# Gated convolution and RWKV-style mixing, then a top-4 expert layer

A Trainium2 kernel in raw Bass, and a series of changes to it. Each change is traced through the code, then its result is given.

The kernel projects 256 normalised tokens in blocks of weight columns. It then runs a chunked recurrent mixer over four head groups (`bt`) and two token chunks (`c`), and merges the result into `Y` for the output product. After a residual add and a norm, the tensor engine transposes `HN` and computes router logits, and the vector engine picks four of 32 experts per token. A loop over rounds and experts gathers up to 64 tokens per expert and adds the gated results into `ps[0]` to `ps[3]`. The tensor, vector, scalar, GpSimd and sync engines each run their own program, and counting semaphores such as `merged`, `wout_done`, `dve_h`, `pe_h` and `sel_ready` order every shared buffer and PSUM bank.

## The inputs

The reference program's inputs, by name, type and shape:

~~~text
x: float32 [1, 256, 1024]
norm_mix_g: float32 [1, 1024]
w_in: float32 [1, 1024, 8480]
conv_w: float32 [1, 3, 1024]
shift_mu: float32 [1, 3360]
decay_w0: float32 [1, 1024]
decay_w2: float32 [1, 64, 1024]
iclr_a0: float32 [1, 1024]
iclr_a2: float32 [1, 64, 1024]
gate_g2: float32 [1, 160, 1024]
k_k: float32 [1, 1024]
k_a: float32 [1, 1024]
r_k: float32 [1, 16, 64]
ln_x_g: float32 [1, 1024]
ln_x_b: float32 [1, 1024]
w_out: float32 [1, 1024, 1024]
norm_ffn_g: float32 [1, 1024]
router_w: float32 [1, 1024, 32]
router_b: float32 [1, 32]
exp_w1: float32 [1, 32, 1024, 2048]
exp_b1: float32 [1, 32, 2048]
exp_w2: float32 [1, 32, 1024, 1024]
exp_b2: float32 [1, 32, 1024]
norm_final_g: float32 [1024]
~~~

## The kernel

This version passes the check below. Parts that the changes do not touch are left out, as marked.

~~~python
from contextlib import ExitStack
import numpy as np
import concourse.bass as bass
from concourse import mybir
ALU = mybir.AluOpType
ACT = mybir.ActivationFunctionType
F32 = mybir.dt.float32
BF16 = mybir.dt.bfloat16
I32 = mybir.dt.int32
U32 = mybir.dt.uint32
AX_X = mybir.AxisListType.X
P = 128
T = 256
D = 1024
TT = T // P
KT = D // P
HEAD = 64
E = 32
TOP = 4
CAP = 64
NORM_EPS, GN_EPS = 1e-5, 64e-5
ALPHA, LIMIT = 1.702, 7.0
KAPPA = float(np.exp(-0.5))
FAR = 1.0e4
COL_GB, COL_GC, COL_XIN = 0, D, 2 * D
COL_R, COL_K, COL_V = 3 * D, 4 * D, 5 * D
COL_LORA = 6 * D
LORA = 288
COL_GATE_CONV = COL_LORA + LORA
COL_GATE_RWKV = COL_GATE_CONV + D
CHUNK = 512
CONSTS = ["ident", "above", "above_eq", "below", "below16", "above16", "pair16", "pair32",
          "head_ones", "ones", "slot", "expert", "pick"]
C_AT = {n: i * P for i, n in enumerate(CONSTS)}
PARAMS = [("norm_mix_g", 8), ("mu_r", 8), ("mu_k", 8), ("mu_v", 8), ("mu_lora", 3), ("w0", 8), ("a0", 8),
# ... lines 36 to 40 left out
NPAR = _n
def constants():
    p, f = np.arange(P)[:, None], np.arange(P)[None, :]
    pair = lambda b: (p // (2 * b) == f // (2 * b)) & (p // b % 2 == 0) & (f // b % 2 == 1)
    same16 = p // 16 == f // 16
    m = {
        "ident": p == f, "above": f > p, "above_eq": f >= p, "below": f < p,
        "below16": (f < p) & same16, "above16": (f > p) & same16,
        "pair16": pair(16), "pair32": pair(32),
        "head_ones": p // HEAD == f // HEAD, "ones": p == p + 0 * f,
        "slot": f % CAP + 0 * p, "expert": f % E + 0 * p, "pick": (p % E == f % E) & (p < 3 * E),
    }
    return np.concatenate([np.asarray(m[n], np.float32) for n in CONSTS], axis=1)
def build(nc, x, w_in, w_out, norm_ffn_g, norm_final_g, w2, a2, g2, router_w, router_b,
          exp_w1, exp_b1, exp_w2, exp_b2, params, consts, out):
    with ExitStack() as ctx:
        def sb(name, shape, dt=F32):
            return ctx.enter_context(nc.sbuf_tensor(name, shape, dt))
        def sem(name):
            return ctx.enter_context(nc.semaphore(name))
# ... lines 61 to 67 left out
        Y = SW
# ... lines 69 to 81 left out
        C = lambda n, w=P: cst[:, C_AT[n]:C_AT[n] + w]
        pc = lambda n, m, h=P: par[0:h, P_AT[n] + m:P_AT[n] + m + 1]
        ps = [ctx.enter_context(nc.psum_tensor(f"ps{i}", [P, 512], F32)) for i in range(8)]
# ... lines 85 to 160 left out
        NIN = len(stream)
        stream += [(w_out, 0, CHUNK), (w_out, CHUNK, CHUNK)]
        def chunk(n):
            s = 2 * (n % 3)
            return ring[:, s:s + 2, :].rearrange("p s c -> p (s c)").rearrange("p (k c) -> p k c", k=KT)
        def chunk_in(n):
            return slot_in[2 * (n % 3)], 16 * (n // 3 + 1)
# ... lines 168 to 170 left out
        N_SHIFT = 27
        def blocks_until(n):
            last = max(i for i, blk in enumerate(blocks) if blk[0] == n)
            return last + 1 + (3 * KT if last >= N_SHIFT else 0)
        NPE, ND, NA = 18, 16, 8
        def flat_ring(i):
            return ring[:, i]
        def shifted(b):
            n, _, h = blocks[b]
            if b < 3:
                return CS[0:h, b, :]
            return (Kt, R, V)[(b - 3) // 8][:, (b - 3) % 8, :]
        SLOT = [2, 3, 11, 6, 7, 8, 9, 10, 0, 1, 4, 5]
        HB = flat(i_XN).rearrange("p (t d) -> p t d", t=TT)
        HN = flat(i_CS).rearrange("p (t d) -> p t d", t=TT)
        HNT = arr(flat(i_TMP))
# ... lines 187 to 218 left out
        def _(sp):
# ... lines 220 to 234 left out
            def load_expert(e, it):
                for j in range(12):
                    sp.wait_ge(w_used, it * 12 + j + 1)
                    if j < 8:
                        src = exp_w1[0, bass.ds(e, 1), j * P:(j + 1) * P, :].rearrange("a p n -> p (a n)")
                        dst = ring[:, SLOT[j], :]
                    else:
                        src = exp_w2[0, bass.ds(e, 1), (j - 8) * 2 * P:(j - 7) * 2 * P, :].rearrange(
                            "a (s p) n -> p (a s) n", p=P)
                        dst = ring[:, SLOT[j], :].rearrange("p (s n) -> p s n", s=2)
                    sp.dma_start(dst, src).then_inc(expert_in[j], 16)
            with sp.Fori(0, E) as e:
                load_expert(e, e)
# ... lines 248 to 260 left out
        def _(pe):
# ... lines 262 to 272 left out
            def bank_free(b):
                if b < 4:
                    pe.wait_ge(xn_ready, KT)
                elif b - 4 < N_SHIFT:
                    pe.wait_ge(blk_shifted, b - 3)
                else:
                    pe.wait_ge(blk_copied, b - 3 - N_SHIFT)
            def project(b, n, c0, width):
                bank_free(b)
                s, v = chunk_in(n)
                pe.wait_ge(s, v)
                for k in range(KT):
                    last = mm(ps[b % 4][0:width, 0:T], chunk(n)[:, k, c0:c0 + width], XN[:, k, :],
                              start=k == 0, stop=k == KT - 1)
                last.then_inc(blk_done, 1)
            def head_sums(src, banks):
                for i, b in enumerate(banks):
                    last = mm(ps[b][:, :], C("head_ones"), src[:, 512 * i:512 * i + 512], start=True, stop=True)
                last.then_inc(pe_sum, 1)
            for b in range(N_SHIFT):
                n, c0, width = blocks[b]
                project(b, n, c0, width)
            pe.wait_ge(lora_in, 64)
            pe.wait_ge(lora_act, 3)
            b = N_SHIFT
            for kind in range(3):
                for m in range(KT):
                    bank_free(b)
                    o, cs = ps[b % 4][:, 0:T], slice(m * P, (m + 1) * P)
                    if kind == 0:
                        last = mm(o, flat(i_GB)[0:64, cs], CS[0:64, 0, :], start=True, stop=True)
                    elif kind == 1:
                        last = mm(o, flat(i_GB)[64:128, cs], CS[64:128, 0, :], start=True, stop=True)
                    else:
                        mm(o, flat(i_GB)[:, D + m * P:D + (m + 1) * P], CS[:, 1, :], start=True, stop=False)
                        last = mm(o, flat(i_XI)[0:32, cs], CS[0:32, 2, :], start=False, stop=True)
                    last.then_inc(blk_done, 1)
                    b += 1
            for i in range(N_SHIFT, len(blocks)):
# ... lines 312 to 314 left out
                if i == N_SHIFT + 7:
                    pe.wait_ge(dve_step, 1)
                    head_sums(flat(i_TMP), (4, 5, 6, 7))
                if i == N_SHIFT + 23:
                    pe.wait_ge(dve_step, 4)
                    head_sums(flat(i_BON), (4, 5, 6, 7))
            pe.wait_ge(blk_done, len(blocks) + 3 * KT)
            pe.sem_inc(w_used, 2)
            pe.wait_ge(dve_step, 5)
            pe.wait_ge(blk_copied, len(blocks) + 24 - N_SHIFT)
            for g, (src, c) in enumerate([(V, 0), (V, 1), (AA, 0), (Kt, 0)]):
                for half in range(2):
                    for i in range(4):
                        last = nc.tensor.transpose(ps[2 * g + half][:, i * P:(i + 1) * P],
                                                   src[:, 4 * half + i, c * P:(c + 1) * P], C("ident"))
                    last.then_inc(pe_tok, 1)
            pe.wait_ge(act_tok, 8)
# ... lines 332 to 335 left out
            def four(c, bank, lhs, rhs):
                for i in range(4):
                    last = mm(ps[4 * c + bank][:, i * P:(i + 1) * P], lhs(i), rhs(i), start=True, stop=True)
                return last
            def head(arr_, bt, c):
                rows, m0 = slice(64 * (bt % 2), 64 * (bt % 2) + 64), 4 * (bt // 2)
                return lambda i: arr_[rows, m0 + i, tok(c)]
            u = lambda arr_, c: (lambda i: U4(arr_[:, c, :], i))
            def first(bt, c):
                if bt:
                    pe.wait_ge(dve_l[c], bt * ND)
                    pe.wait_ge(act_l[c], bt * NA)
                four(c, 0, head(AA, bt, c), head(KK, bt, c))
                four(c, 1, head(KK, bt, c), head(AA, bt, c)).then_inc(pe_l[c], 1)
            def second(bt, c):
                if bt:
                    pe.wait_ge(y_taken[c], bt)
                    if not c:
                        pe.wait_ge(s_taken, bt)
                four(c, 2, head(Kt, bt, c), head(KK, bt, c))
                four(c, 3, head(Kt, bt, c), head(R, bt, c)).then_inc(pe_l[c], 1)
# ... lines 357 to 359 left out
            for bt in range(4):
# ... lines 361 to 367 left out
                four(0, 0, head(AA, bt, 0), head(R, bt, 0)).then_inc(pe_l[0], 1)
                second(bt, 1)
                pe.wait_ge(dve_l[1], bt * ND + 1)
                four(1, 0, head(AA, bt, 1), head(R, bt, 1)).then_inc(pe_l[1], 1)
                for c in range(2):
                    pe.wait_ge(dve_l[c], bt * ND + 5)
                    four(c, 1, u(mAT, c), u(mA, c))
                    four(c, 2, u(mA, c), u(mAT, c)).then_inc(pe_l[c], 1)
                if bt == 2:
                    for c in range(2):
                        pe.wait_ge(y_taken[c], bt)
                        pe.wait_ge(dve_l[c], bt * ND + 7)
                    head_sums(flat(i_SW)[:, 0:1024], (0, 4))
                for c in range(2):
                    pe.wait_ge(act_l[c], bt * NA + 1)
                    pe.wait_ge(dve_l[c], bt * ND + 6)
                    four(c, 3, u(mP, c), u(mE, c)).then_inc(pe_l[c], 1)
                for c in range(2):
                    pe.wait_ge(act_l[c], bt * NA + 2)
                    four(c, 1, u(mPT, c), u(mP, c))
                    four(c, 2, u(mP, c), u(mPT, c)).then_inc(pe_l[c], 1)
                for c in range(2):
                    pe.wait_ge(act_l[c], bt * NA + 3)
                    pe.wait_ge(dve_l[c], bt * ND + 8)
                    four(c, 3, u(mA, c), u(mE, c)).then_inc(pe_l[c], 1)
                if bt == 2:
                    pe.wait_ge(y_centred, 1)
                    head_sums(yt, (0, 4))
                for c in range(2):
                    pe.wait_ge(act_l[c], bt * NA + 4)
                    four(c, 1, u(mAT, c), u(mA, c)).then_inc(pe_l[c], 1)
                for c in range(2):
                    pe.wait_ge(act_l[c], bt * NA + 5)
                    pe.wait_ge(dve_l[c], bt * ND + 9)
                    four(c, 3, u(mP, c), u(mE, c)).then_inc(pe_l[c], 1)
                if bt == 2:
                    pe.wait_ge(y_var, 1)
                def product_z(c):
                    if c:
                        pe.wait_ge(s_taken, bt + 1)
                    for i in range(4):
                        z = Q4(ps[4 * c + 3], i)
                        last = mm(z, U4(mAK[:, c, :], i), vtok[:, c, hcol(i)], start=True, stop=not c)
                        if c:
                            last = mm(z, KK[rows, m0 + i, tok(1)], st[rows, m0 + i, :], start=False, stop=True)
                    last.then_inc(z_done[c], 1)
                for lv in range(3):
# ... lines 415 to 423 left out
                    for c in range(2):
                        for i in range(4):
                            if lv < 2:
                                last = mm(U4(ps[4 * c + 1], i), U4(mL[:, c, :], i), U4(mE[:, c, :], i),
                                          start=True, stop=True)
                            else:
                                last = mm(small(ps[4 * c + 1], i), mL[64:128, c, i * P:i * P + 64],
                                          mE[64:128, c, i * P + 64:i * P + 128], start=True, stop=True)
                        last.then_inc(pe_l[c], 1)
                    if lv == 2:
                        product_z(0)
                    for c in range(2):
                        pe.wait_ge(act_l[c], bt * NA + 6 + lv)
                        pe.wait_ge(dve_l[c], bt * ND + 11 + 2 * lv)
                        for i in range(4):
                            cut = U4 if lv < 2 else small
                            last = mm(cut(ps[4 * c + 2], i), cut(mPT[:, c, :], i), cut(mP[:, c, :], i),
                                      start=True, stop=True)
                        last.then_inc(pe_l[c], 1)
                def product_u(c):
                    pe.wait_ge(z_taken[c], bt + 1)
                    for i in range(4):
                        last = mm(Q4(ps[4 * c + 3], 4 + i), U4(mE[:, c, :], i), Q4(zb[:, c, :], i), start=True, stop=True)
                    last.then_inc(u_made[c], 1)
                def product_y(c):
                    pe.wait_ge(u_taken[c], bt + 1)
                    pe.wait_ge(dve_l[c], bt * ND + 16)
                    for i in range(4):
                        o = ps[4 * c + 2][rows, i * P:(i + 1) * P]
                        mm(o, Q4(ub[:, c, :], i), U4(mRB[:, c, :], i), start=True, stop=False)
                        last = mm(o, vtok[:, c, hcol(i)], U4(mRK[:, c, :], i), start=False, stop=not c)
                        if c:
                            last = mm(o, st[rows, m0 + i, :], R[rows, m0 + i, tok(1)], start=False, stop=True)
                    last.then_inc(y_made[c], 1)
                pe.wait_ge(dve_l[0], bt * ND + 16)
# ... lines 459 to 462 left out
                for i in range(4):
                    o = ps[3][rows, i * HEAD:(i + 1) * HEAD]
                    mm(o, btok[:, hcol(i)], Q4(ub[:, 0, :], i), start=True, stop=False)
                    last = mm(o, ktok[:, hcol(i)], vtok[:, 0, hcol(i)], start=False, stop=True)
                last.then_inc(s_made, 1)
                product_y(0)
                product_z(1)
                if bt < 3:
                    first(bt + 1, 1)
                pe.wait_ge(dve_l[1], bt * ND + 16)
                product_u(1)
                if bt < 3:
                    second(bt + 1, 0)
                product_y(1)
            for c in range(2):
                pe.wait_ge(y_taken[c], 4)
            pe.sem_inc(w_used, 5)
            head_sums(flat(i_SW)[:, 1024:2048], (4, 5))
            def out_product(t, half, k0, n=4):
                s, v = chunk_in(NIN + half)
                pe.wait_ge(s, v)
                for k in range(k0, k0 + n):
                    last = mm(ps[2 * t + half][:, :], Y[:, k, t * P:(t + 1) * P], chunk(NIN + half)[:, k, :],
                              start=k == 0, stop=k == KT - 1)
                return last
            pe.wait_ge(merged, 1)
            pe.wait_ge(s_taken, 4)
            out_product(0, 0, 0)
            pe.wait_ge(y_centred, 2)
            head_sums(yt, (6, 7))
            out_product(0, 1, 0)
            for half in range(2):
                out_product(1, half, 0)
            for t in range(TT):
                for k0 in (4, 6):
                    pe.wait_ge(merged, 2 + (k0 - 4) // 2)
                    for half in range(2):
                        last = out_product(t, half, k0, 2)
                last.then_inc(wout_done, 1)
            pe.wait_ge(wout_done, TT)
            pe.sem_inc(w_used, 4)
            for t in range(TT):
                pe.wait_ge(dve_h, 2 + 2 * t)
                for k in range(KT):
                    last = nc.tensor.transpose(ps[4 + 2 * t + k // 4][:, (k % 4) * P:(k % 4) * P + P],
                                               HN[:, t, k * P:(k + 1) * P], C("ident"))
                    if k % 4 == 3:
                        last.then_inc(pe_h, 1)
            pe.wait_ge(late_in, 16 * 4)
            for t in range(TT):
                pe.wait_ge(act_h, 2 + 2 * t + 2)
                for k in range(KT):
                    last = mm(ps[t][:, 0:E], HNT[:, k, t * P:(t + 1) * P], rw[:, k, :],
                              start=k == 0, stop=k == KT - 1)
                last.then_inc(pe_h, 1)
            pe.wait_ge(dve_h, 6)
            mm(ps[7][:, 0:E], C("above"), msk[:, 0, :], start=True, stop=True)
            mm(ps[7][:, E:2 * E], C("ones"), msk[:, 0, :], start=True, stop=False)
            mm(ps[7][:, E:2 * E], C("above"), msk[:, 1, :], start=False, stop=True)
            mm(ps[7][:, 2 * E:3 * E], C("ones"), msk[:, 0, :], start=True, stop=False)
            mm(ps[7][:, 2 * E:3 * E], C("ones"), msk[:, 1, :], start=False, stop=True)
            pe.wait_ge(dve_h, 7)
            for t in range(TT):
                last = nc.tensor.transpose(ps[5][0:E, t * P:(t + 1) * P], gw[:, t, 0:E], C("ident"))
            last.then_inc(pe_h, 1)
            def gather():
                for k in range(KT):
                    for t in range(TT):
                        for s in range(3):
                            last = mm(ps[6][:, k * CAP:(k + 1) * CAP], H3[:, t, s, k * P:(k + 1) * P],
                                      sel[:, t, :], start=t + s == 0, stop=t + s == 3)
                last.then_inc(gathered, 1)
            def turn_gates():
                for t in range(TT):
                    last = nc.tensor.transpose(ps[7][:, t * P:(t + 1) * P], gsel[:, t, :], C("ident"))
                last.then_inc(gate_turned, 1)
            pe.wait_ge(gates_copied, 1)
            for t in range(TT):
                for half in range(2):
                    mm(ps[2 * t + half][:, :], gwT[:, t * P:(t + 1) * P], b2s[0:E, half * 512:half * 512 + 512],
                       start=True, stop=True)
            pe.wait_ge(sel_ready, 4)
            pe.wait_ge(h3_cast, 3 * TT)
            gather()
            turn_gates()
            n_rounds = pe.value_load(rounds[0:1, 0:1], min_val=1, max_val=4)
            with pe.Fori(0, n_rounds) as r:
                with pe.Fori(0, E) as e:
                    it = r * E + e
                    pe.wait_ge(u_free, it + 1)
                    for part in range(2):
                        for half in range(2):
                            last = mm(ps[4 + part][64 * half:64 * half + 64, :], oh[:, :],
                                      b1s[0:3 * E, part * D + half * 512:part * D + half * 512 + 512],
                                      start=True, stop=False)
                    last.then_inc(b1_used, 1)
                    pe.wait_ge(xe_ready, it + 1)
# ... lines 560 to 573 left out
                    for j in range(4):
# ... lines 575 to 582 left out
                        last.then_inc(w_used, 1)
                    pe.wait_ge(sel_ready, (it + 2) * 4)
                    gather()
                    pe.wait_ge(y_ready, it + 1)
                    for t in range(TT):
                        for half in range(2):
                            last = mm(ps[2 * t + half][:, :], gts[64 * half:64 * half + 64, t * P:(t + 1) * P],
                                      yb[64 * half:64 * half + 64, :], start=False, stop=False, skip_group_check=True)
                    last.then_inc(combined, 1)
                    turn_gates()
        @block.scalar
        def _(act):
# ... lines 595 to 618 left out
            for kind, dst in enumerate((SW, AA, G, GC, XI, GB, G1, G2)):
# ... lines 620 to 634 left out
                if kind == 4:
                    act.wait_ge(dve_step, 3)
                    af(flat(i_SW), flat(i_SW), ACT.Exp, scale=-KAPPA).then_inc(act_step, 1)
                    af(flat(i_TMP), flat(i_CS), ACT.Exp, scale=-KAPPA).then_inc(act_step, 1)
                    act.wait_ge(act_step, 3)
# ... lines 640 to 645 left out
            def root(half):
                act.wait_ge(y_var, half + 1)
                af(yt, yt, ACT.Sqrt).then_inc(y_root, 1)
            act.wait_ge(dve_step, 6)
            for bt in range(4):
# ... lines 651 to 657 left out
                def take(c, k, dst, bank):
                    act.wait_ge(pe_l[c], n_pe(c, k))
                    af(dst[:, c, :], ps[4 * c + bank][:, :], ACT.Copy).then_inc(act_l[c], 1)
                def take_z(c):
                    act.wait_ge(z_done[c], bt + 1)
                    af(zb[:, c, :], ps[4 * c + 3][:, 0:4 * HEAD], ACT.Copy).then_inc(z_taken[c], 1)
# ... lines 664 to 684 left out
                        take_z(1)
                    act.wait_ge(u_made[c], bt + 1)
                    af(ub[:, c, :], ps[4 * c + 3][:, 4 * HEAD:8 * HEAD], ACT.Copy).then_inc(u_taken[c], 1)
                    act.wait_ge(y_made[c], bt + 1)
                    af(Y[rows, m0:m0 + 4, c * P:(c + 1) * P],
                       ps[4 * c + 2][rows, :].rearrange("p (m t) -> p m t", m=4), ACT.Copy).then_inc(y_taken[c], 1)
            act.wait_ge(w_used, 8)
            for t in range(TT):
                act.dma_start(HB[:, t, :], x[0, t * P:(t + 1) * P, :]).then_inc(xres_in, 16)
            act.dma_start(rw, router_w[0].rearrange("(k p) e -> p k e", p=P)).then_inc(late_in, 16)
            act.dma_start(rb, router_b[0:1, :].partition_broadcast(P)).then_inc(late_in, 16)
            root(1)
            act.wait_ge(merged, 3)
            act.dma_start(gffn, norm_ffn_g[0:1, :].partition_broadcast(P)).then_inc(gffn_in, 16)
            act.dma_start(gfin, norm_final_g.partition_broadcast(P)).then_inc(late_in, 16)
            act.dma_start(b2s[0:E, :], exp_b2[0]).then_inc(late_in, 16)
            def root_of_squares(t, src, dst, ready, n, signal):
                act.wait_ge(ready, n)
                af(HN[:, t, :], HB[:, t, :], ACT.Square, accum_out=col[:, src + t:src + t + 1]).then_inc(act_chain, 1)
                squares[0] += 1
                act.wait_ge(act_chain, squares[0])
                af(col[:, dst + t:dst + t + 1], col[:, src + t:src + t + 1], ACT.Sqrt, scale=1.0 / D,
                   bias=col[:, 30:31]).then_inc(signal, 1)
            squares = [0]
            for t in range(TT):
                root_of_squares(t, 8, 12, dve_h, 1 + 2 * t, act_h)
            def part(s_, t):
                if s_ == 0:
                    act.wait_ge(dve_h, 2 + 2 * t)
                else:
                    act.wait_ge(h3_left, 2 * (s_ - 1) + t + 1)
                af(H3[:, t, s_, :], HN[:, t, :] if s_ == 0 else h3tmp[t], ACT.Copy).then_inc(h3_cast, 1)
            for t in range(TT):
                for half in range(2):
                    act.wait_ge(pe_h, 2 * t + half + 1)
                    af(HNT[:, 4 * half:4 * half + 4, t * P:(t + 1) * P],
                       ps[4 + 2 * t + half][:, :].rearrange("p (k n) -> p k n", k=4), ACT.Copy).then_inc(act_h, 1)
                part(0, t)
            for t in range(TT):
                part(1, t)
            act.wait_ge(dve_h, 5)
            af(ge[:, :, 0:TOP], ge[:, :, 0:TOP], ACT.Exp).then_inc(act_h, 1)
            for t in range(TT):
                part(2, t)
# ... lines 729 to 741 left out
            for t in range(TT):
                root_of_squares(t, 16, 20, dve_h, 8 + t, act_h)
        @block.gpsimd
        def _(pool):
            for s_ in range(2):
                for t in range(TT):
                    pool.wait_ge(h3_cast, 2 * s_ + t + 1)
                    nc.gpsimd.tensor_tensor(h3tmp[t], HN[:, t, :] if s_ == 0 else h3tmp[t], H3[:, t, s_, :],
                                            ALU.subtract).then_inc(h3_left, 1)
        @block.vector
        def _(v):
            tt, ts, stt, cp = nc.vector.tensor_tensor, nc.vector.tensor_scalar, nc.vector.scalar_tensor_tensor, nc.vector.tensor_copy
            linked = [0]
            def link(ins):
                linked[0] += 1
                ins.then_inc(dve_chain, 1)
                v.wait_ge(dve_chain, linked[0])
            def per_feature(name, n=T):
                return par[:, P_AT[name]:P_AT[name] + KT].unsqueeze(2).to_broadcast([P, KT, n])
            def root_mean(src, dst, signal):
                ts(col[:, dst:dst + 2], col[:, src:src + 2], 1.0 / D, NORM_EPS, ALU.mult, ALU.add).then_inc(signal, 1)
            nc.vector.memset(col[:, 30:31], NORM_EPS)
            v.wait_ge(act_rms, 2)
# ... lines 765 to 777 left out
            for b in range(N_SHIFT):
# ... lines 779 to 781 left out
                o = shifted(b)
                stt(o[:, 1:T], ps[b % 4][0:h, 0:T - 1], mu, o[:, 1:T], ALU.mult, ALU.add).then_inc(blk_shifted, 1)
            v.wait_ge(blk_shifted, N_SHIFT)
            link(tt(KK, Kt, per_feature("k_k"), ALU.mult))
# ... lines 786 to 797 left out
            link(tt(SW, CS, SW, ALU.subtract))
            v.wait_ge(pe_sum, 1)
            for i in range(4):
                last = ts(flat(i_TMP)[:, 512 * i:512 * i + 512], ps[4 + i][:, :], 1e-24, None, ALU.max)
# ... lines 802 to 818 left out
            link(tt(Kt, Kt, CS, ALU.mult))
            v.wait_ge(pe_sum, 2)
            for i in range(4):
                s_ = slice(512 * i, 512 * i + 512)
# ... lines 823 to 838 left out
            def factors(step):
                if step == 0:
                    link(tt(G, G, G2, ALU.mult))
                if step == 1:
                    link(tt(BON, BON, per_feature("ln_b"), ALU.add))
                if step == 2:
                    link(tt(BON, BON, G, ALU.mult))
                if step == 3:
                    link(tt(BON, BON, XI, ALU.add))
                if step == 4:
                    link(tt(G, G, per_feature("ln_g"), ALU.mult))
                    v.sem_inc(factors_ready, 1)
# ... lines 851 to 864 left out
            ys = lambda half: flat(i_SW)[:, 1024 * half:1024 * half + 1024]
            def centre(half, banks):
                v.wait_ge(pe_sum, 3 + 2 * half)
                for i, b in enumerate(banks):
                    s_ = slice(512 * i, 512 * i + 512)
                    last = stt(ys(half)[:, s_], ps[b][:, :], -1.0 / HEAD, ys(half)[:, s_], ALU.mult, ALU.add)
                link(last)
                link(tt(yt, ys(half), ys(half), ALU.mult))
                v.sem_inc(y_centred, 1)
            def variance(half, banks):
                v.wait_ge(pe_sum, 4 + 2 * half)
                for i, b in enumerate(banks):
                    last = ts(yt[:, 512 * i:512 * i + 512], ps[b][:, :], 1.0 / HEAD, GN_EPS, ALU.mult, ALU.add)
                link(last)
                v.sem_inc(y_var, 1)
# ... lines 880 to 895 left out
            def mask_first(bt, c):
                v.wait_ge(pe_l[c], bt * NPE + 1)
                for dst, bank, name in ((mAT, 0, "above16"), (mA, 1, "below16"), (mL, 1, "below")):
                    tt(b4(dst[:, c, :]), b4(ps[4 * c + bank][:, :]), mask(name), ALU.mult).then_inc(dve_l[c], 1)
            def first_e(bt, c):
                if bt:
                    v.wait_ge(u_made[c], bt)
                v.wait_ge(dve_l[c], bt * ND + 1)
                tt(b4(mE[:, c, :]), b4(mAT[:, c, :]), mask("ident"), ALU.add).then_inc(dve_l[c], 1)
            def mask_second(bt, c):
                v.wait_ge(pe_l[c], bt * NPE + 2)
                if bt:
                    v.wait_ge(y_made[c], bt)
                tt(b4(mAK[:, c, :]), b4(ps[4 * c + 2][:, :]), mask("above"), ALU.mult).then_inc(dve_l[c], 1)
                tt(b4(mRK[:, c, :]), b4(ps[4 * c + 3][:, :]), mask("above_eq"), ALU.mult).then_inc(dve_l[c], 1)
# ... lines 911 to 914 left out
            for bt in range(4):
                q, m0 = bt % 2, 4 * (bt // 2)
                rows = slice(64 * q, 64 * q + 64)
                def at(c, k):
                    v.wait_ge(pe_l[c], bt * NPE + k)
                def done(c, ins):
                    ins.then_inc(dve_l[c], 1)
                def own(c, k):
                    v.wait_ge(dve_l[c], bt * ND + k)
# ... lines 924 to 943 left out
                for lv in range(3):
                    for c in range(2):
# ... lines 946 to 948 left out
                        else:
                            done(c, cp(b4(mP[0:64, c, :])[:, :, 0:64], b4(ps[4 * c + 1][0:64, :])[:, :, 0:64]))
                    for c in range(2):
                        at(c, 12 + 3 * lv)
                        own(c, 10 + 2 * lv)
                        if lv < 2:
                            done(c, tt(mE[:, c, :], mE[:, c, :], ps[4 * c + 2][:, :], ALU.add))
                        else:
                            done(c, cp(b4(mE[0:64, c, :])[:, :, 64:128], b4(ps[4 * c + 2][0:64, :])[:, :, 0:64]))
                    if bt == 0 and lv < 2:
                        factors(3 + lv)
# ... lines 960 to 977 left out
            for t in range(TT):
                v.wait_ge(wout_done, t + 1)
                v.wait_ge(xres_in, 16 * TT)
                for half in range(2):
                    s_ = slice(512 * half, 512 * half + 512)
                    last = tt(HB[:, t, s_], HB[:, t, s_], ps[2 * t + half][:, :], ALU.add)
                last.then_inc(dve_h, 1)
                v.wait_ge(gffn_in, 16)
                v.wait_ge(act_h, t + 1)
                link(nc.vector.reciprocal(col[:, 14 + t:15 + t], col[:, 12 + t:13 + t]))
                stt(HN[:, t, :], HB[:, t, :], col[:, 14 + t:15 + t], gffn, ALU.mult, ALU.mult).then_inc(dve_h, 1)
            for t in range(TT):
                v.wait_ge(pe_h, 5 + t)
                link(tt(lg[:, t, :], ps[t][:, 0:E], rb, ALU.add))
                link(nc.vector.max(mx[:, t, :], lg[:, t, :]))
                link(nc.vector.max_index(mi[:, t, :], mx[:, t, :], lg[:, t, :]))
            link(cp(mif[:], mi[:]))
            link(tt(ge[:, :, 0:TOP], mx[:, :, 0:TOP], mx[:, :, 0:1].to_broadcast([P, TT, TOP]), ALU.subtract))
            v.sem_inc(dve_h, 1)
            for t in range(TT):
                link(tt(hot[:, t], C("expert", E).unsqueeze(2).to_broadcast([P, E, TOP]),
                        mif[:, t, 0:TOP].unsqueeze(1).to_broadcast([P, E, TOP]), ALU.is_equal))
            link(nc.vector.tensor_reduce(msk[:], hot, AX_X, ALU.add))
            v.sem_inc(dve_h, 1)
            v.wait_ge(act_h, 7)
            link(nc.vector.tensor_reduce(cnt[:, 0:TT], ge[:, :, 0:TOP], AX_X, ALU.add))
            link(nc.vector.reciprocal(cnt[:, 2:2 + TT], cnt[:, 0:TT]))
            link(tt(ge[:, :, 0:TOP], ge[:, :, 0:TOP], cnt[:, 2:2 + TT].unsqueeze(2).to_broadcast([P, TT, TOP]), ALU.mult))
            for t in range(TT):
                link(tt(hot[:, t], hot[:, t], ge[:, t, 0:TOP].unsqueeze(1).to_broadcast([P, E, TOP]), ALU.mult))
            link(nc.vector.tensor_reduce(gw[:, :, 0:E], hot, AX_X, ALU.add))
            link(cp(gw[:, :, E:E + 1], gw[:, :, 0:1]))
            v.sem_inc(dve_h, 1)
            v.wait_ge(pe_h, 7)
            cp(gwT, ps[5][0:E, 0:T]).then_inc(gates_copied, 1)
            link(ts(rk[:, :, 0:E], msk[:], -FAR, FAR, ALU.mult, ALU.add))
            link(tt(rk[:, :, 0:E], rk[:, :, 0:E], ps[7][:, 0:2 * E].rearrange("p (t e) -> p t e", t=TT), ALU.add))
            link(ts(rk[:, :, E:E + 1], rk[:, :, 0:1], -float(CAP), None, ALU.add))
            link(nc.vector.tensor_reduce(cnt[:, 4:5], ps[7][:, 2 * E:3 * E], AX_X, ALU.max))
            link(ts(cnt[:, 5:6], cnt[:, 4:5], float(CAP), 1.0, ALU.is_gt, ALU.add))
            for n in range(2, T // CAP):
                link(stt(cnt[:, 5:6], cnt[:, 4:5], float(n * CAP), cnt[:, 5:6], ALU.is_gt, ALU.add))
            link(cp(rounds[:], cnt[:, 5:6]))
            v.sem_inc(rounds_in, 1)
            n_rounds = v.value_load(rounds[0:1, 0:1], min_val=1, max_val=4)
            v.sem_inc(u_free, 1)
            def select(e):
                tt(sel[:], C("slot", CAP).unsqueeze(1).to_broadcast([P, TT, CAP]),
                   rk[:, :, bass.ds(e, 1)].to_broadcast([P, TT, CAP]), ALU.is_equal).then_inc(sel_ready, 1)
                for t in range(TT):
                    ts(gsel[:, t, :], C("slot"), rk[:, t, bass.ds(e, 1)], gw[:, t, bass.ds(e, 1)],
                       ALU.is_equal, ALU.mult).then_inc(sel_ready, 1)
                ts(oh[:], C("ones", CAP)[0:3 * E], cst[0:3 * E, bass.ds(e + C_AT["pick"], 1)], None,
                   ALU.mult).then_inc(sel_ready, 1)
            select(0)
            with v.Fori(0, n_rounds) as r:
                with v.Fori(0, E) as e:
                    it = r * E + e
                    v.wait_ge(gate_turned, it + 1)
                    cp(gts[:, 0:T], ps[7][:, 0:T]).then_inc(gt_ready, 1)
                    v.wait_ge(w_used, it * 12 + 20)
                    ts(glu, ps[4][:, :], LIMIT, None, ALU.min).then_inc(glu_ready, 1)
                    ts(lin, ps[5][:, :], LIMIT, -LIMIT, ALU.min, ALU.max).then_inc(u_free, 1)
                    v.wait_ge(u_free, it + 2)
                    v.wait_ge(glu_ready, it + 1)
                    stt(lin, lin, 1.0, glu, ALU.add, ALU.mult).then_inc(lin_ready, 1)
                    v.wait_ge(sig_ready, it + 1)
                    v.wait_ge(lin_ready, it + 1)
                    tt(actb, lin, sig, ALU.mult).then_inc(act_ready, 1)
                    select(e + 1)
                    v.wait_ge(w_used, it * 12 + 24)
                    cp(yb, ps[7][:, :]).then_inc(y_ready, 1)
                v.wait_ge(sel_ready, (r + 1) * (4 * E) + 4)
                ts(rk[:], rk[:], -float(CAP), None, ALU.add).then_inc(round_ready, 1)
                v.wait_ge(round_ready, r + 1)
            v.wait_ge(combined, n_rounds * E)
            for t in range(TT):
                for half in range(2):
                    s_ = slice(512 * half, 512 * half + 512)
                    last = tt(HB[:, t, s_], HB[:, t, s_], ps[2 * t + half][:, :], ALU.add)
                last.then_inc(dve_h, 1)
            for t in range(TT):
                v.wait_ge(act_h, 8 + t)
                link(nc.vector.reciprocal(col[:, 22 + t:23 + t], col[:, 20 + t:21 + t]))
                stt(HB[:, t, :], HB[:, t, :], col[:, 22 + t:23 + t], gfin, ALU.mult, ALU.mult).then_inc(out_ready, 1)
_DIRECT = ["x", "w_in", "w_out", "norm_ffn_g", "norm_final_g", "decay_w2", "iclr_a2", "gate_g2", "router_w",
           "router_b", "exp_w1", "exp_b1", "exp_w2", "exp_b2"]
def kernel(**inputs):
# ... lines 1066 to 1077 left out
    args = [nc.dram_tensor(f"in_{n}", a.shape, mybir.dt.from_np(a.dtype), kind="ExternalInput").ap()
            for n, a in arrays.items()]
    args.append(nc.dram_tensor("out_0", (1, T, D), F32, kind="ExternalOutput").ap())
# ... lines 1081 to 1084 left out
~~~

## The check

Each version is built for the chip and then run in the instruction-level simulator with its race detector on. The run must end, and the outputs must be finite and agree with the reference within bounds. A version can fail by a data race (a PSUM bank conflict among them), a semaphore race, a deadlock, NaN or inf, wrong values, a read of memory that it has not written, or a refusal by the build. The simulator fills memory that was never written with NaN and refuses most reads of bytes that still belong to an earlier tile.

## Change 1, to the kernel above

~~~diff
--- before.py
+++ after.py
@@ -987,8 +987,8 @@
                 link(nc.vector.reciprocal(col[:, 14 + t:15 + t], col[:, 12 + t:13 + t]))
                 stt(HN[:, t, :], HB[:, t, :], col[:, 14 + t:15 + t], gffn, ALU.mult, ALU.mult).then_inc(dve_h, 1)
             for t in range(TT):
-                v.wait_ge(pe_h, 5 + t)
-                link(tt(lg[:, t, :], ps[t][:, 0:E], rb, ALU.add))
+                v.wait_ge(pe_h, 3 + 3 * t)
+                link(tt(lg[:, t, :], ps[0][:, t * E:(t + 1) * E], rb, ALU.add))
                 link(nc.vector.max(mx[:, t, :], lg[:, t, :]))
                 link(nc.vector.max_index(mi[:, t, :], mx[:, t, :], lg[:, t, :]))
             link(cp(mif[:], mi[:]))
@@ -1009,10 +1009,10 @@
             link(cp(gw[:, :, E:E + 1], gw[:, :, 0:1]))
             v.sem_inc(dve_h, 1)
             v.wait_ge(pe_h, 7)
-            cp(gwT, ps[5][0:E, 0:T]).then_inc(gates_copied, 1)
             link(ts(rk[:, :, 0:E], msk[:], -FAR, FAR, ALU.mult, ALU.add))
             link(tt(rk[:, :, 0:E], rk[:, :, 0:E], ps[7][:, 0:2 * E].rearrange("p (t e) -> p t e", t=TT), ALU.add))
             link(ts(rk[:, :, E:E + 1], rk[:, :, 0:1], -float(CAP), None, ALU.add))
+            link(cp(gwT, ps[5][0:E, 0:T]))
             link(nc.vector.tensor_reduce(cnt[:, 4:5], ps[7][:, 2 * E:3 * E], AX_X, ALU.max))
             link(ts(cnt[:, 5:6], cnt[:, 4:5], float(CAP), 1.0, ALU.is_gt, ALU.add))
             for n in range(2, T // CAP):
~~~

The vector engine now reads both tiles' logits from columns of ps[0] at pe_h 3 + 3 * t, and the gwT copy moves later and signals dve_chain through link. Two things are to be checked: whether ps[0][:, t * E:(t + 1) * E] holds tile t's logits at that pe_h count, and whether the tensor engine's wait for gates_copied at 1 is still satisfied.

In the transposes, `if k % 4 == 3:` raises `pe_h` twice per tile, so counts 1 and 2 belong to tile 0 and counts 3 and 4 to tile 1. Only then come the logits, `mm(ps[t][:, 0:E], ...)`, which raise 5 for `ps[0]` and 6 for `ps[1]`. At t = 0 the vector engine now waits for 3, which says that four transposes into `ps[6]` are finished. The eight products into `ps[0]` are not covered by that count, so its `tt` read of `ps[0]` and their writes are unordered. The PSUM page of the Trainium skill calls a TensorE write beside a VectorE read of one bank and quadrant a hardware error. At t = 1 the count 6 suffices, but tile 1's logits lie in `ps[1]`, not in columns 32 to 63 of `ps[0]`.

The removed copy carried `.then_inc(gates_copied, 1)`, while `link` raises only `dve_chain`. The tensor engine's `pe.wait_ge(gates_copied, 1)` has lost the increment it counted, a second fault. Both engines reach the logits before that point, so the race on `ps[0]` is met first.

Verdict: it fails with a data race.

Result: the version failed with a data race.

~~~text
PsumBankConflict: PSUM bank conflict (core 0): DVE READ(ps0) and the earlier PE WRITE(ps0) both use PSUM bank 0, partitions 0-31, and nothing orders them: the earlier instruction is PE instruction #1584 and engine DVE is only synchronized with PE instructions through #1572. Two engines may not access one 2048-byte PSUM bank within the same 32-partition quadrant at the same time, reads included and whether or not their bytes overlap (here partitions 0-127 on PE and 0-127 on DVE): the bank is one single-ported RAM per partition and the hardware does not arbitrate. On trn2 the NEFF runs to completion and NRT reports TRAINIUM_NC_ERROR_TYPE_PSUM_COLLISION (NRT_EXEC_COMPLETED_WITH_ERR, code 1004), a colliding read can return corrupted data and a colliding Activation or DVE write is mostly dropped; measured for every pairing of a PE write, an Activation read or write and a DVE read or write in one block, clean across quadrants and across banks. Order the two with a semaphore wait, or put them on different banks. (neuron-cc's scheduler fences such pairs, in a pass concourse does not run; Tile serializes the accesses to each PSUM bank.)
[cut]
~~~

## Change 2, to the kernel above

~~~diff
--- before.py
+++ after.py
@@ -536,15 +536,14 @@
                 for t in range(TT):
                     last = nc.tensor.transpose(ps[7][:, t * P:(t + 1) * P], gsel[:, t, :], C("ident"))
                 last.then_inc(gate_turned, 1)
-            pe.wait_ge(gates_copied, 1)
-            for t in range(TT):
-                for half in range(2):
-                    mm(ps[2 * t + half][:, :], gwT[:, t * P:(t + 1) * P], b2s[0:E, half * 512:half * 512 + 512],
-                       start=True, stop=True)
             pe.wait_ge(sel_ready, 4)
             pe.wait_ge(h3_cast, 3 * TT)
             gather()
             turn_gates()
+            for t in range(TT):
+                for half in range(2):
+                    mm(ps[2 * t + half][:, :], gwT[:, t * P:(t + 1) * P], b2s[0:E, half * 512:half * 512 + 512],
+                       start=True, stop=True)
             n_rounds = pe.value_load(rounds[0:1, 0:1], min_val=1, max_val=4)
             with pe.Fori(0, n_rounds) as r:
                 with pe.Fori(0, E) as e:
~~~

The products of gwT and b2s into ps[0] to ps[3] move behind gather and turn_gates, and the tensor engine's wait for gates_copied is removed. Two things are to be checked: whether the remaining waits order the vector engine's copy into gwT before these products read it, and whether these start=True products write ps[0] to ps[3] before the loop accumulates there with start=False.

`select(0)` raises `sel_ready` once for `sel`, twice for `gsel` and once for `oh`, so `pe.wait_ge(sel_ready, 4)` needs all four of its instructions. In the vector program `cp(gwT, ps[5][0:E, 0:T])` stands before them, with eight linked instructions between, from the first `ts` on `rk` to `cp(rounds[:], cnt[:, 5:6])`. Each `link` waits for its instruction to complete. The Trainium skill's PSUM page makes the VectorE queue strict FIFO, and its VectorE page measures that one intervening instruction already removes a stale read. The copy is therefore finished at count 4. The same wait follows the linked reads of `ps[0]` and `ps[1]` for the logits, and `b2s` is covered by the earlier `pe.wait_ge(late_in, 16 * 4)`.

`gather()` writes `ps[6]` and `turn_gates()` writes `ps[7]`, so neither touches `ps[0]` to `ps[3]`. The four `start=True` products fill those banks over 128 partitions and 512 columns, and they precede both `pe.Fori` loops in the tensor program. The TensorE page states that matmuls complete in program order, so the `start=False` products find the bias in place and add to it.

Verdict: it passes the check.

Result: the version passed the check.

## Change 3, to the kernel above

~~~diff
--- before.py
+++ after.py
@@ -493,24 +493,21 @@
             out_product(0, 1, 0)
             for half in range(2):
                 out_product(1, half, 0)
-            for t in range(TT):
-                for k0 in (4, 6):
-                    pe.wait_ge(merged, 2 + (k0 - 4) // 2)
-                    for half in range(2):
-                        last = out_product(t, half, k0, 2)
-                last.then_inc(wout_done, 1)
-            pe.wait_ge(wout_done, TT)
+            pe.wait_ge(merged, 2)
+            for t in range(TT):
+                for half in range(2):
+                    out_product(t, half, 4).then_inc(wout_done, 1)
+            pe.wait_ge(wout_done, 2 * TT)
             pe.sem_inc(w_used, 4)
             for t in range(TT):
-                pe.wait_ge(dve_h, 2 + 2 * t)
+                pe.wait_ge(dve_h, 3 + t)
                 for k in range(KT):
                     last = nc.tensor.transpose(ps[4 + 2 * t + k // 4][:, (k % 4) * P:(k % 4) * P + P],
                                                HN[:, t, k * P:(k + 1) * P], C("ident"))
                     if k % 4 == 3:
                         last.then_inc(pe_h, 1)
-            pe.wait_ge(late_in, 16 * 4)
-            for t in range(TT):
                 pe.wait_ge(act_h, 2 + 2 * t + 2)
+                pe.wait_ge(late_in, 16 * 4)
                 for k in range(KT):
                     last = mm(ps[t][:, 0:E], HNT[:, k, t * P:(t + 1) * P], rw[:, k, :],
                               start=k == 0, stop=k == KT - 1)
~~~

The tensor engine finishes the output product after one wait for merged at 2, signals wout_done per half, and runs each tile's logits right after its transposes. Two things are to be checked: whether merged at 2 implies that Y is final for k from 4 to 7, and whether the vector engine's wait for wout_done at t + 1 covers both of tile t's banks.

`out_product(t, half, 4)` uses the default `n=4` and reads `Y[:, k, t * P:(t + 1) * P]` for k = 4, 5, 6 and 7. The removed loop shows which count stands for which k: `pe.wait_ge(merged, 2 + (k0 - 4) // 2)` asks for 2 before k = 4 and 5, and for 3 before k = 6 and 7. The scalar engine still counts that third signal with `act.wait_ge(merged, 3)`. At `merged` 2 only k up to 5 is final. After the new wait the tensor engine goes from k = 5 to k = 6 into `ps[0]` with no further wait, while the vector engine's update of `Y` for k = 6 and 7 is still open. Read and write of those columns are unordered.

`wout_done` now rises once per half, in the order `ps[0]`, `ps[1]`, `ps[2]`, `ps[3]`. At t = 0 the vector engine's wait for 1 covers `ps[0]`, yet it also reads `ps[1]`. At t = 1 its wait for 2 covers neither `ps[2]` nor `ps[3]`. This second fault is met later, because the read of k = 6 precedes the first `wout_done` increment.

Verdict: it fails with a data race.

Result: the version failed with a data race.

~~~text
RaceCondition: Single-core race (core 0)
WRITE(work) without proper synchronization with prior op READ(work) which is PE instruction #1547, but this WRITE is only synchronized with PE instructions through #1532.
Prior Instruction I-2290 :  PE Matmult out=[dt.float32@ps0_set:[[512, 128], [1, 512]]] in=[dt.float32@ring_set+11264:[[24576, 128], [1, 512]], dt.float32@work_set+11776:[[20480, 128], [1, 128]]] start_tensor_calc=False stop_tensor_calc=False tile_size=(128, 128) tile_position=(0, 0) 
Current Instruction I-3650 : DVE TensorTensor wait:S[dve_chain]>=62 out=[dt.float32@work_set+11776:[[20480, 128], [1, 512]]] in=[dt.float32@work_set+11776:[[20480, 128], [1, 512]], dt.float32@work_set+9728:[[20480, 128], [1, 512]]] op=AluOpType.mult  update:S[dve_chain]++1
~~~
